# A change to a kernel

A Trainium2 kernel in raw Bass. Each change is traced through the code before it is run; then its result is given, and at the end why.

## The inputs

From the reference program:

~~~python
D_MODEL = 1024
BATCH = 1
SEQ = 512
DEPTH = 2
N_EVEN = (DEPTH + 1) // 2
N_ODD = DEPTH // 2
D_FF = 2816
MIX_WIDTH = D_MODEL
ATTN_WIDTH = MIX_WIDTH // 2
DIFF_HEADS = 4
DIFF_HEAD_DIM = ATTN_WIDTH // (2 * DIFF_HEADS)
DIFF_V_DIM = 2 * DIFF_HEAD_DIM
POOL_WIDTH = MIX_WIDTH - ATTN_WIDTH
POOL_GROUPS = 4
POOL_GROUP_DIM = POOL_WIDTH // POOL_GROUPS
POOL_WINDOWS = (2, 4, 8, 16)
EVEN_IN = 3 * ATTN_WIDTH + POOL_WIDTH
CONV_WIDTH = 3
CONV_DIM = D_MODEL
Q_BLOCK = 128
EPS = 1e-6
kernel_name = "hybrid_diffattn_pool_shortconv_macaron"
_drawn_inputs = setup_inputs
def setup_inputs(seed: int = 0) -> dict:
    key = jax.random.key(seed)
    ks = iter(jax.random.split(key, 32))
    f32 = jnp.float32
    def nrm(shape, fan_in):
        return jax.random.normal(next(ks), shape, f32) * (fan_in ** -0.5)
    def gain(shape):
        return jnp.ones(shape, f32) + 0.05 * jax.random.normal(next(ks), shape, f32)
    return {
        "x": jax.random.normal(next(ks), (BATCH, SEQ, D_MODEL), f32),
        "ffn1_norm": gain((DEPTH, D_MODEL)),
        "ffn1_w_gate": nrm((DEPTH, D_MODEL, D_FF), D_MODEL),
        "ffn1_w_up": nrm((DEPTH, D_MODEL, D_FF), D_MODEL),
        "ffn1_w_down": nrm((DEPTH, D_FF, D_MODEL), D_FF),
        "ffn2_norm": gain((DEPTH, D_MODEL)),
        "ffn2_w_gate": nrm((DEPTH, D_MODEL, D_FF), D_MODEL),
        "ffn2_w_up": nrm((DEPTH, D_MODEL, D_FF), D_MODEL),
        "ffn2_w_down": nrm((DEPTH, D_FF, D_MODEL), D_FF),
        "mix_norm": gain((DEPTH, D_MODEL)),
        "even_w_in": nrm((N_EVEN, D_MODEL, EVEN_IN), D_MODEL),
        "even_w_out": nrm((N_EVEN, MIX_WIDTH, D_MODEL), MIX_WIDTH),
        "q_gain": gain((N_EVEN, DIFF_HEAD_DIM)),
        "k_gain": gain((N_EVEN, DIFF_HEAD_DIM)),
        "subln_gain": gain((N_EVEN, DIFF_V_DIM)),
        "lambda_q1": 0.1 * jax.random.normal(next(ks), (N_EVEN, DIFF_HEAD_DIM), f32),
        "lambda_k1": 0.1 * jax.random.normal(next(ks), (N_EVEN, DIFF_HEAD_DIM), f32),
        "lambda_q2": 0.1 * jax.random.normal(next(ks), (N_EVEN, DIFF_HEAD_DIM), f32),
        "lambda_k2": 0.1 * jax.random.normal(next(ks), (N_EVEN, DIFF_HEAD_DIM), f32),
        "w_pool": nrm((N_EVEN, POOL_GROUPS, POOL_GROUP_DIM, POOL_GROUP_DIM), POOL_GROUP_DIM),
        "pool_scale": gain((N_EVEN, POOL_WIDTH)),
        "odd_w_in": nrm((N_ODD, D_MODEL, 3 * CONV_DIM), D_MODEL),
        "conv_w": nrm((N_ODD, CONV_WIDTH, CONV_DIM), CONV_WIDTH),
        "odd_w_out": nrm((N_ODD, CONV_DIM, D_MODEL), CONV_DIM),
    }
def setup_inputs(seed=0):
    import zlib
    import numpy as np
    out = dict(_drawn_inputs(seed))
    spreads = {}
    factors = {'lambda_k2': 3.644}
    for name, (base, spread) in spreads.items():
        noise = np.random.default_rng([zlib.crc32(name.encode()), seed]).standard_normal(out[name].shape)
        drawn = base * np.exp(spread * noise) if base else spread * noise
        out[name] = __import__('jax').numpy.asarray(drawn.astype(out[name].dtype))
    for name, factor in factors.items():
        out[name] = (out[name] * factor).astype(out[name].dtype)
    return out
~~~

## The kernel

This version passes the check below. Parts that the changes do not touch are left out, as marked.

~~~python
from contextlib import ExitStack
import concourse.bass as bass
from concourse import mybir
F32 = mybir.dt.float32
F32R = mybir.dt.float32r
ALU = mybir.AluOpType
ACT = mybir.ActivationFunctionType
AX_X = mybir.AxisListType.X
P = 128
D = 1024
T = 512
FF = 2816
NB = D // P
TB = T // P
FT = FF // P
HEADS = 4
HD = 64
WINDOWS = (2, 4, 8, 16)
CONV = 3
EPS = 1e-6
LAM_INIT = 0.8 - 0.6
MASKED = -1e30
RING = 4
UNIT = 8 * P
PAD = 8
DOWN_UNITS = (6, 6, 5, 5)
# ... lines 27 to 32 stand in the diff
K_BANK = POOL_BANK = 1
V_BANK = 2
SCORE_BANKS = (2, 4)
OUT_BANKS = (6, 7)
WT0, Y0, V0, Q0, K0, POOLED, WPOOL = 1, 5, 13, 17, 19, 20, 21
NORM_ROWS = 6 * NB
COL_CONV = NORM_ROWS
COL_PSCALE = COL_CONV + CONV * NB
COL_QGAIN = COL_PSCALE + HEADS
COL_KGAIN, COL_SUB, N_COLS = COL_QGAIN + 1, COL_QGAIN + 2, COL_QGAIN + 3
def build(nc, x_in, ffn1_norm, ffn1_w_gate, ffn1_w_up, ffn1_w_down, ffn2_norm, ffn2_w_gate,
# ... lines 44 to 55 left out
    with ExitStack() as ctx:
        def sb(name, shape, dt=F32):
# ... lines 58 to 60 left out
        with nc.sbuf_tensor("x_tok", [P, TB, D], F32) as x_tok:
            pass
        with nc.sbuf_tensor("sq_qk", [P, 2, T], F32) as sq_qk:
# ... lines 64 to 66 left out
        gx = sb("gx", [P, NB, 2, T], F32R)
# ... lines 68 to 70 left out
        R = sb("R", [P, T])
        acc = sb("acc", [P, T])
        gbuf = sb("gbuf", [P, PAD + T])
        zbuf = sb("zbuf", [P, PAD + T])
        ubuf = sb("ubuf", [P, T])
        sqbuf = sb("sqbuf", [P, T])
        obuf = sb("obuf", [P, T])
        probs = sb("probs", [P, 2, 2, T])
        ident = sb("ident", [P, P])
# ... lines 80 to 82 left out
        rows = sb("rows", [N_COLS, P])
        cols = sb("cols", [P, N_COLS])
# ... lines 85 to 97 left out
        lam_rows = sb("lam_rows", [P, 4, HD])
        lam_prod = sb("lam_prod", [P, 2, HD])
        lam_sum = sb("lam_sum", [P, 2])
        lam_exp = sb("lam_exp", [P, 2])
        lam_pair = sb("lam_pair", [P, 2])
        sub_gain = sb("sub_gain", [P, 1])
        ps = ctx.enter_context(nc.psum_tensor("ps", [P, 8, T], F32))
# ... lines 105 to 111 stand in the diff
         v_hi, v_ready, q_hi, q_sq, q_taken, k_sq, k_taken, u_taken,
         qk_stats, qk_ms, qk_root, qk_diag, qk_spread, k_scaled, k_hi, k_ready,
# ... lines 114 to 122 stand in the diff
                "v_hi v_ready q_hi q_sq q_taken k_sq k_taken u_taken "
                "qk_stats qk_ms qk_root qk_diag qk_spread k_scaled k_hi k_ready "
# ... lines 125 to 133 stand in the diff
            return 16 * (rnd + 1) + (16 * NB if phase in ("odd_out", "ffn3") else 0)
        def units_used(rnd, slot):
# ... lines 136 to 141 stand in the diff
            return (gbuf, zbuf)[g % 2][:, PAD:]
        block = ctx.enter_context(nc.Block())
        @block.sync
        def _(sp):
            def load(rnd, slot, *parts, first=False):
                if not first:
                    sp.wait_ge(lo_done, RING * (rnd - 1) + slot + 1)
                at = 0
                for src in parts:
                    _, blocks, n = src.shape
                    sp.dma_start(raw[:, slot, at:at + blocks * n].rearrange("p (a n) -> p a n", a=blocks),
                                 src).then_inc(raw_in[slot], 16)
                    at += blocks * n
# ... lines 155 to 160 stand in the diff
                r1 = r0 + FT // 2
                def two_tiles(i, first=False):
                    for s in range(2):
                        load(r0 + i, 2 * s, columns(w_gate[layer], (2 * i + s) * P), first=first)
# ... lines 165 to 170 stand in the diff
                    for s in range(RING):
                        load(r1 + m, s, columns(w_down[layer], m * P, DOWN_FIRST[s], DOWN_UNITS[s]))
            def out_projection(name, w):
# ... lines 174 to 179 stand in the diff
            r0 = start["even"]
            for s in range(RING):
                load(r0, s, columns(even_w_in[0], 2 * T, 2 * s, 2, T))
            for n in range(3 * HEADS):
                head, kind = divmod(n, 3)
                load(r0 + 1 + n // RING, n % RING, columns(even_w_in[0], (0, T, 3 * T)[kind] + head * P))
                if n == 2:
                    sp.wait_ge(norm_ms, 2)
                    sp.dma_start(acc[:, :].rearrange("p (g d) -> p g d", g=HEADS),
                                 w_pool[0].rearrange("g c d -> c g d")).then_inc(wpool_in, 16)
# ... lines 190 to 201 left out
        def _(pool):
# ... lines 203 to 208 left out
            pool.wait_ge(consts, 6)
            pool.affine_select(out=ident[:, :], in_=ident[:, :], compare_op=ALU.not_equal, fill=1.0,
                               base=0, pattern=[[-1, P]], channel_multiplier=1).then_inc(consts, 1)
            pool.affine_select(out=mask[:, :], in_=mask[:, :], compare_op=ALU.is_ge, fill=MASKED,
                               base=0, pattern=[[-1, P]], channel_multiplier=1).then_inc(consts, 1)
            pool.wait_ge(consts, 8)
            pool.memset(halves[0:HD, 0:1], 1.0).then_inc(consts, 1)
            pool.wait_ge(consts, 9)
            pool.memset(halves[HD:P, 1:2], 1.0).then_inc(consts, 1)
            pool.wait_ge(consts, 10)
# ... lines 219 to 224 stand in the diff
                pe.matmul(dst, lhs[0], rhs[0], start=begin, stop=False)
                pe.matmul(dst, lhs[0], rhs[1], start=False, stop=False)
                return pe.matmul(dst, lhs[1], rhs[0], start=False, stop=end)
            def weight(slot, i, n=P):
                return whi[:, slot, i * n:(i + 1) * n], wlo[:, slot, i * n:(i + 1) * n]
            def gxb(k, a=0, b=T):
                return gx[:, k, 0, a:b], gx[:, k, 1, a:b]
            def hb(k, a=0, b=T, p0=0, p1=P):
                return h[p0:p1, k, 0, a:b], h[p0:p1, k, 1, a:b]
            def column_block(rnd, slot, bank, norm=None):
                pe.wait_ge(lo_done, RING * rnd + slot + 1)
                for k in range(NB):
                    if norm is not None:
                        pe.wait_ge(gx_ready, NB * norm + k + 1)
                    last = product(ps[:, bank, :], weight(slot, k), gxb(k), k == 0, k == NB - 1)
                last.then_inc(w_used, 1)
            def stats_of_norm(r):
                pe.wait_ge(sq_added, NB * (r + 1))
                for tb in range(TB):
                    last = pe.matmul(ps[:, STAT_BANK, tb:tb + 1], acc[:, tb * P:(tb + 1) * P], ones[:, 0:1],
                                     start=True, stop=True)
                last.then_inc(norm_stats, 1)
            def spread_of_norm(r):
                pe.wait_ge(norm_diag, r + 1)
                pe.matmul(ps[:, SPREAD_BANK, :], ones[:, :], obuf[:, :], start=True,
                          stop=True).then_inc(norm_spread, 1)
            def transpose_result(m, s, first=False):
# ... lines 252 to 254 left out
                for tb in range(TB):
                    last = pe.transpose(ps[:, OUT_BANKS[s], tb * P:(tb + 1) * P],
                                        fin(s)[:, tb * P:(tb + 1) * P], ident[:, :])
                last.then_inc(outT_ps, 1)
            def ffn(f):
# ... lines 260 to 262 left out
                def two_tiles(i, first=False):
                    for s in range(2):
                        new = first and s == 0
                        if not first:
                            pe.wait_ge(up_scaled, FT * f + 2 * i + s - 1)
                        column_block(r0 + i, 2 * s, GATE_BANKS[s], phase - 1 if new else None)
                        if new:
                            stats_of_norm(phase - 1)
# ... lines 271 to 295 stand in the diff
                        down_tile(2 + s, s)
                    with pe.Fori(2, NB // 2) as i:
                        for s in range(2):
                            m = 2 * i + s
                            transpose_result(m - 2, s)
# ... lines 301 to 316 stand in the diff
                for c in range(2):
                    p0, p1 = c * HD, (c + 1) * HD
                    last = product(ps[:, SCORE_BANKS[qb % 2] + c, 0:(qb + 1) * P],
                                   hb(Q0 + hd % 2, qb * P, (qb + 1) * P, p0, p1),
                                   hb(K0, 0, (qb + 1) * P, p0, p1), True, True)
                last.then_inc(scores_ready, 1)
            def transpose_weights(hd, qb):
# ... lines 324 to 326 left out
                for kb in range(qb + 1):
                    last = pe.transpose(ps[:, STAT_BANK, kb * P:(kb + 1) * P],
                                        probs[:, qb % 2, 0, kb * P:(kb + 1) * P], ident[:, :])
                last.then_inc(wt_ps, 1)
            def even_mixer():
# ... lines 332 to 346 left out
                for st in range(HEADS + 2):
# ... lines 348 to 409 left out
                    if 0 <= prev < HEADS:
# ... lines 411 to 415 left out
                        for kb in range(TB):
                            last = product(ps[:, SPREAD_BANK, kb * P:T], hb(V0 + kb, prev * P, (prev + 1) * P),
                                           hb(WT0 + kb, kb * P, T), kb == 0, kb == TB - 1)
                        last.then_inc(o_ps, 1)
                    if cur < HEADS:
                        pe.wait_ge(k_sq, cur + 1)
                        if prev < 0:
                            pe.wait_ge(norm_ready, 2)
                        for j in range(2):
                            for tb in range(TB):
                                last = pe.matmul(ps[:, STAT_BANK, 4 * tb + 2 * j:4 * tb + 2 * j + 2],
# ... lines 427 to 441 stand in the diff
                                k = 2 * q + j
# ... lines 443 to 449 stand in the diff
                                stats_of_norm(4)
                        if first and s == 0:
                            spread_of_norm(4)
# ... lines 453 to 475 stand in the diff
            ffn(2)
            odd_mixer()
            ffn(3)
        @block.scalar
        def _(act):
            def round_unit(rnd, slot, blocks=NB, first=False, phase=None):
                act.wait_ge(raw_in[slot], loaded(rnd, phase))
                if not first:
                    act.wait_ge(w_used, units_used(rnd - 1, slot))
                act.activation(whi[:, slot, 0:blocks * P], raw[:, slot, 0:blocks * P],
# ... lines 486 to 496 stand in the diff
                act.wait_ge(ms_ready, count)
                act.activation(sd[:, :, 0:n], ms[:, :, 0:n], ACT.Sqrt).then_inc(done, 1)
            def ffn(f):
# ... lines 500 to 502 left out
                def activate(t):
                    act.wait_ge(gate_scaled, FT * f + t + 1)
                    act.activation(gbuf[:, PAD:], gbuf[:, PAD:], ACT.Silu).then_inc(silu_done, 1)
                    act.wait_ge(cols_ready, 1)
                    act.wait_ge(h_new, FT * f + t + 1)
# ... lines 508 to 521 stand in the diff
                round_unit(r1 - 1, 3, phase=name)
                activate(FT - 2)
                for s in range(RING):
                    round_unit(r1, s, DOWN_UNITS[s], phase=name)
                activate(FT - 1)
                def next_tile(m):
                    for s in range(RING):
                        round_unit(r1 + m + 1, s, DOWN_UNITS[s], phase=name)
                if f < 3:
                    with act.Fori(0, NB - 1) as m:
                        next_tile(m)
# ... lines 533 to 539 stand in the diff
                    store_result(NB - 2, 0)
                    store_result(NB - 1, 1)
                if f < 3:
                    blocks = 6 if f == 2 else NB
                    after = "odd" if f == 2 else None
                    round_unit(r1 + NB, 0, blocks, phase=after)
                    round_unit(r1 + NB, 1, blocks, phase=after)
                    residual(phase, NB - 1)
            def out_projection(name, phase):
                with act.Fori(0, NB // RING) as i:
# ... lines 550 to 558 stand in the diff
                              probs[:, s, 0, :].rearrange("p (b n) -> p b n", b=TB)).then_inc(stored[s], 16)
            def exps(hd, qb):
# ... lines 561 to 563 left out
                for c in range(2):
                    last = act.activation(probs[:, qb % 2, c, 0:(qb + 1) * P],
                                          ps[:, SCORE_BANKS[qb % 2] + c, 0:(qb + 1) * P], ACT.Exp,
                                          scale=qscale[:, qb, c:c + 1], bias=nbias[:, qb % 2, c:c + 1],
# ... lines 568 to 576 left out
            def even_mixer():
# ... lines 578 to 589 left out
                for st in range(HEADS + 2):
# ... lines 591 to 628 left out
                    if 0 <= prev < HEADS:
# ... lines 630 to 632 left out
                        act.activation(sqbuf[:, :], ps[:, SPREAD_BANK, :], ACT.Square).then_inc(o_sq, 1)
                    if cur < HEADS:
                        root(qk_ms, cur + 1, 4, qk_root)
                        act.wait_ge(pooled_new, cur + 1)
                        act.activation(h[:, POOLED, 0, :], pooled(cur), ACT.Copy).then_inc(pooled_hi, 1)
                out_projection("even_out", 2)
# ... lines 639 to 650 stand in the diff
                group(0, stats=True)
                with act.Fori(1, NB - 1) as g:
# ... lines 653 to 678 stand in the diff
            ffn(2)
            odd_mixer()
            ffn(3)
        @block.vector
        def _(dve):
            steps = [0]
            def then(instruction):
                steps[0] += 1
                instruction.then_inc(step, 1)
                dve.wait_ge(step, steps[0])
            def split_unit(rnd, slot, blocks=NB):
# ... lines 690 to 707 stand in the diff
            def clear_acc():
                then(dve.memset(acc[:, :], 0.0))
            def inverse_root(n, ms_done, root_done, count):
                a, b, c, d = rs[:, :, 0:n], nt[:, :, 0:n], ms[:, :, 0:n], sd[:, :, 0:n]
                dve.wait_ge(ms_done, count)
                dve.wait_ge(root_done, count)
# ... lines 714 to 733 left out
            def ffn(f):
# ... lines 735 to 737 left out
                def hidden(t, s):
# ... lines 739 to 746 left out
                    dve.tensor_tensor(ubuf[:, :], gbuf[:, PAD:], ubuf[:, :], ALU.mult).then_inc(h_new, 1)
                    dve.wait_ge(hhi_done, FT * f + t + 1)
                    dve.tensor_tensor(h[:, t, 1, :], ubuf[:, :], h[:, t, 0, :],
                                      ALU.subtract).then_inc(h_ready, 1)
                def two_tiles(i):
                    split_unit(r0 + i, 2)
                    split_unit(r0 + i, 3)
                    hidden(2 * i, 0)
                    split_unit(r0 + i + 1, 0)
# ... lines 756 to 768 stand in the diff
                split_unit(r1 - 1, 3)
                hidden(FT - 2, 0)
                for s in range(RING):
                    split_unit(r1, s, DOWN_UNITS[s])
                hidden(FT - 1, 1)
                clear_acc()
                def next_tile(m):
                    for s in range(RING):
                        split_unit(r1 + m + 1, s, DOWN_UNITS[s])
# ... lines 778 to 807 left out
            def out_projection(name, phase):
                with dve.Fori(0, NB // RING) as i:
                    for s in range(RING):
                        split_unit(start[name] + i + (s + 2) // RING, (s + 2) % RING)
                        residual(phase, RING * i + s, RES_BANKS[s % 2], 1.0, w_used,
                                 units_used(start[name] + i, s))
# ... lines 814 to 856 left out
            def even_mixer():
# ... lines 858 to 871 left out
                for st in range(HEADS + 2):
# ... lines 873 to 937 left out
                    if cur < HEADS:
# ... lines 939 to 946 left out
                        for c in range(2):
                            last = diagonal(sq_qk[:, c, :], rs[:, :, 2 + c:3 + c])
                        last.then_inc(qk_diag, 1)
# ... lines 950 to 953 left out
                dve.wait_ge(y_ready, HEADS)
                clear_acc()
# ... lines 956 to 977 stand in the diff
                        if j == 0:
                            dve.tensor_scalar(sqbuf[:, :], shifted, tap, None, ALU.mult).then_inc(conv_step, 1)
                        else:
                            dve.scalar_tensor_tensor(sqbuf[:, :], shifted, tap, sqbuf[:, :], ALU.mult,
                                                     ALU.add).then_inc(conv_step, 1)
                        dve.wait_ge(conv_step, 5 * g + 3 + j)
                    dve.tensor_tensor(obuf[:, :], obuf[:, :], sqbuf[:, :], ALU.mult).then_inc(conv_new, 1)
# ... lines 985 to 1016 stand in the diff
            ffn(2)
            odd_mixer()
            ffn(3)
_INS = ["x", "ffn1_norm", "ffn1_w_gate", "ffn1_w_up", "ffn1_w_down", "ffn2_norm", "ffn2_w_gate", "ffn2_w_up",
        "ffn2_w_down", "mix_norm", "even_w_in", "even_w_out", "q_gain", "k_gain", "subln_gain", "lambda_q1",
        "lambda_k1", "lambda_q2", "lambda_k2", "w_pool", "pool_scale", "odd_w_in", "conv_w", "odd_w_out"]
_OUT = ((1, T, D), "float32")
# ... lines 1024 to 1035 left out
    shape, dtype = _OUT
# ... lines 1037 to 1040 left out
~~~

## The check

Each version is built for the chip and then run in the instruction-level simulator with its race detector on. The run must end, and the outputs must be finite and agree with the reference within bounds. A version can fail by a data race, a semaphore race, a deadlock, NaN or inf, wrong values, a read of memory that it has not written, or a refusal by the build. The simulator fills memory that was never written with NaN and refuses most reads of bytes that still belong to an earlier tile. The race detector takes semaphore waits and drains, with what follows from them, as order. Queue order serves between TensorE's matmuls and transposes, except in the row-tile case below; on another engine it does not order a compute instruction's write after an earlier compute instruction's read, whatever the distance. It also counts as data races, when nothing orders them, two engines on one PSUM bank and 32-partition quadrant, reads included; two matmuls from different row tiles of one tiling mode into one bank and quadrant; and two Pool instructions in which different Q7 cores both read or both write the same 16 partitions, the cores being counted from each operand's start partition. A wait on an engine's compute instruction covers its earlier compute instructions. Most reads of SBUF or PSUM bytes last written under another tensor's name are refused, padding included.

## Change 1, to the kernel above

~~~diff
--- before.py
+++ after.py
@@ -27,6 +27,7 @@
 DOWN_FIRST = (0, 6, 12, 17)
 GATE_BANKS = (0, 2)
 RES_BANKS = (4, 5)
+GROUP_BANKS = ((0, 1, 2), (3, 6, 7))
 STAT_BANK = 6
 SPREAD_BANK = 7
 Q_BANK = U_BANK = 0
@@ -105,7 +106,7 @@
         raw_in = [sem(f"raw_in{i}") for i in range(RING)]
         x_loaded = [sem(f"x_loaded{i}") for i in range(TB)]
         stored = [sem(f"stored{i}") for i in range(2)]
-        (params_in, lam_in, wpool_in, consts, cols_ps, cols_ready, lam_sum_ready, lam_exp_ready,
+        (first_gains_in, params_in, lam_in, wpool_in, consts, cols_ps, cols_ready, lam_sum_ready, lam_exp_ready,
          hi_done, lo_done, w_used, xT_ps, x_new, xhi_done, sq_done, sq_added, gx_ready,
          norm_stats, norm_ms, norm_root, norm_diag, norm_spread, norm_ready,
          gate_scaled, up_scaled, silu_done, h_new, hhi_done, h_ready,
@@ -114,9 +115,9 @@
          scores_ready, bias_ready, exp_done, w_ready, wt_ps, wt_hi, wt_ready,
          o_ps, o_sq, o_taken, o_stats, o_ms, o_root, o_diag, o_spread, o_scaled, y_hi, y_ready,
          wpool_hi, wpool_ready, pooled_new, pooled_hi, pooled_ready, pool_ps, pool_hi, pool_ready,
-         group_taken, conv_step, conv_new, conv_hi, conv_ready, fin_ready, outT_ps, outT_copied, step) = [
+         group_taken, acc_zero, conv_step, conv_new, conv_hi, conv_ready, fin_ready, outT_ps, outT_copied, step) = [
             sem(name) for name in (
-                "params_in lam_in wpool_in consts cols_ps cols_ready lam_sum_ready lam_exp_ready "
+                "first_gains_in params_in lam_in wpool_in consts cols_ps cols_ready lam_sum_ready lam_exp_ready "
                 "hi_done lo_done w_used xT_ps x_new xhi_done sq_done sq_added gx_ready "
                 "norm_stats norm_ms norm_root norm_diag norm_spread norm_ready "
                 "gate_scaled up_scaled silu_done h_new hhi_done h_ready "
@@ -125,9 +126,10 @@
                 "scores_ready bias_ready exp_done w_ready wt_ps wt_hi wt_ready "
                 "o_ps o_sq o_taken o_stats o_ms o_root o_diag o_spread o_scaled y_hi y_ready "
                 "wpool_hi wpool_ready pooled_new pooled_hi pooled_ready pool_ps pool_hi pool_ready "
-                "group_taken conv_step conv_new conv_hi conv_ready fin_ready outT_ps outT_copied step").split()]
+                "group_taken acc_zero conv_step conv_new conv_hi conv_ready fin_ready outT_ps outT_copied step").split()]
+        FIRST_SPLITS = ((), (0,), (1,), (2,), (), (3,), (), ())
         N_CONSTS = 11
-        N_PARAMS = 11
+        N_PARAMS = 10
         def loaded(rnd, phase):
             if phase == "odd":
                 return 32 * (rnd + 1) + -16 * start["odd"]
@@ -136,6 +138,8 @@
             return RING * rnd + slot + 1
         def spread_cols(src):
             return src.unsqueeze(2).to_broadcast([P, TB, P])
+        def first_squares(m):
+            return (sqbuf, obuf)[m % 2]
         def fin(s):
             return (sqbuf, obuf)[s]
         def pooled(g):
@@ -155,6 +159,20 @@
             def columns(w, col, first_block=0, blocks=NB, width=P):
                 return w.rearrange("(c p) n -> p c n", p=P)[:, first_block:first_block + blocks,
                                                             bass.ds(col, width)]
+            def row_load(row, src, loads):
+                sp.dma_start(rows[row:row + src.shape[0], :], src).then_inc(loads, 16)
+            def parameters():
+                for r, src in ((1, mix_norm[0]), (2, ffn2_norm[0]), (3, ffn1_norm[1]), (4, mix_norm[1]),
+                               (5, ffn2_norm[1])):
+                    row_load(NB * r, src.rearrange("(c p) -> c p", p=P), params_in)
+                row_load(COL_CONV, conv_w[0].rearrange("j (c p) -> (j c) p", p=P), params_in)
+                row_load(COL_PSCALE, pool_scale[0].rearrange("(c p) -> c p", p=P), params_in)
+                for row, src in ((COL_QGAIN, q_gain), (COL_KGAIN, k_gain)):
+                    sp.dma_start(rows[row:row + 1, :].rearrange("a (c p) -> a c p", c=2),
+                                 src.unsqueeze(1).to_broadcast([1, 2, HD])).then_inc(params_in, 16)
+                row_load(COL_SUB, subln_gain, params_in)
+                for j, src in enumerate((lambda_q1, lambda_q2, lambda_k1, lambda_k2)):
+                    sp.dma_start(lam_rows[:, j, :], src.to_broadcast([P, HD])).then_inc(lam_in, 16)
             def ffn(f):
                 w_gate, w_up, w_down, layer, _ = FFNS[f]
                 r0 = start[f"ffn{f}"]
@@ -165,6 +183,7 @@
                         load(r0 + i, 2 * s + 1, columns(w_up[layer], (2 * i + s) * P), first=first)
                 if f == 0:
                     two_tiles(0, first=True)
+                    parameters()
                 with sp.Fori(1 if f == 0 else 0, FT // 2) as i:
                     two_tiles(i)
                 with sp.Fori(0, NB) as m:
@@ -174,6 +193,7 @@
                 with sp.Fori(0, NB // RING) as i:
                     for s in range(RING):
                         load(start[name] + i, s, columns(w, (RING * i + s) * P))
+            row_load(0, ffn1_norm[0].rearrange("(c p) -> c p", p=P), first_gains_in)
             for tb in range(TB):
                 sp.dma_start(x_tok[:, tb, :], x_in[0, tb * P:(tb + 1) * P, :]).then_inc(x_loaded[tb], 16)
             ffn(0)
@@ -219,6 +239,12 @@
             for t in range(max(WINDOWS)):
                 last = pool.memset(counts[:, t:t + 1], 1.0 / (t + 1))
             last.then_inc(consts, 1)
+            pool.memset(acc[:, :], 0.0).then_inc(acc_zero, 1)
+            pool.wait_ge(acc_zero, 1)
+            for m in range(NB):
+                pool.wait_ge(sq_done, m + 1)
+                pool.tensor_tensor(acc[:, :], acc[:, :], first_squares(m)[:, :], ALU.add).then_inc(sq_added, 1)
+                pool.wait_ge(sq_added, m + 1)
         @block.tensor
         def _(pe):
             def product(dst, lhs, rhs, begin, end):
@@ -271,25 +297,54 @@
                         column_block(r0 + i, 2 * s + 1, GATE_BANKS[s] + 1)
                         if new:
                             spread_of_norm(phase - 1)
-                def down_tile(m, s):
+                def first_tiles():
+                    for part in range(2):
+                        for n in range(RING):
+                            if part == 0:
+                                pe.wait_ge(lo_done, n + 1)
+                            for k in range(part * NB // 2, (part + 1) * NB // 2):
+                                if n == 0:
+                                    pe.wait_ge(gx_ready, k + 1)
+                                last = product(ps[:, n, :], weight(n, k), gxb(k), k == 0, k == NB - 1)
+                            if part == 1:
+                                last.then_inc(w_used, 1)
+                            if part == 1 and n == 0:
+                                pe.wait_ge(consts, N_CONSTS)
+                                pe.wait_ge(params_in, 16 * N_PARAMS)
+                                pe.transpose(ps[:, SPREAD_BANK, 0:N_COLS], rows[:, :],
+                                             ident[0:N_COLS, 0:N_COLS]).then_inc(cols_ps, 1)
+                                stats_of_norm(0)
+                            if part == 1 and n == 1:
+                                pe.wait_ge(cols_ready, 2)
+                                spread_of_norm(0)
+                def down_tile(m, s, first=False):
                     for q in range(RING):
                         pe.wait_ge(lo_done, RING * (r1 + m) + q + 1)
                         for j in range(DOWN_UNITS[q]):
                             k = DOWN_FIRST[q] + j
+                            if first and k == FT - 1:
+                                pe.wait_ge(h_ready, FT * (f + 1))
                             last = product(ps[:, RES_BANKS[s], :], weight(q, j), hb(k), k == 0, k == FT - 1)
                         last.then_inc(w_used, 1)
-                two_tiles(0, first=True)
+                if f == 0:
+                    first_tiles()
+                else:
+                    two_tiles(0, first=True)
                 with pe.Fori(1, FT // 2) as i:
                     two_tiles(i)
-                pe.wait_ge(h_ready, FT * (f + 1))
+                pe.wait_ge(h_ready, FT * (f + 1) - 1)
                 if f < 3:
-                    with pe.Fori(0, NB // 2) as i:
+                    pe.wait_ge(x_new, NB * phase - 1)
+                    down_tile(0, 0, first=True)
+                    pe.wait_ge(x_new, NB * phase)
+                    down_tile(1, 1)
+                    with pe.Fori(1, NB // 2) as i:
                         for s in range(2):
                             m = 2 * i + s
                             pe.wait_ge(x_new, NB * phase + m - 1)
                             down_tile(m, s)
                 else:
-                    down_tile(0, 0)
+                    down_tile(0, 0, first=True)
                     down_tile(1, 1)
                     for s in range(2):
                         transpose_result(s, s, first=True)
@@ -301,16 +356,24 @@
                             down_tile(m, s)
                     transpose_result(NB - 2, 0)
                     transpose_result(NB - 1, 1)
-            def out_projection(name, phase, blocks):
+            def out_projection(name, phase, blocks, last_ready, count):
                 r0 = start[name]
-                with pe.Fori(0, NB // RING) as i:
-                    for s in range(RING):
-                        pe.wait_ge(x_new, NB * phase + RING * i + s - 1)
-                        pe.wait_ge(lo_done, RING * (r0 + i) + s + 1)
-                        for j, k in enumerate(blocks):
-                            last = product(ps[:, RES_BANKS[s % 2], :], weight(s, k), hb(Y0 + k),
-                                           j == 0, j == NB - 1)
-                        last.then_inc(w_used, 1)
+                def part(m, js):
+                    for j in js:
+                        last = product(ps[:, RES_BANKS[m % 2], :], weight(m % RING, blocks[j]),
+                                       hb(Y0 + blocks[j]), j == 0, j == NB - 1)
+                    return last
+                for m in range(NB):
+                    pe.wait_ge(x_new, NB * phase + m - 1)
+                    pe.wait_ge(lo_done, RING * r0 + m + 1)
+                    if m < 2:
+                        part(m, range(NB - 1))
+                    else:
+                        part(m, range(NB)).then_inc(w_used, 1)
+                    if m == 1:
+                        pe.wait_ge(last_ready, count)
+                        part(0, [NB - 1]).then_inc(w_used, 1)
+                        part(1, [NB - 1]).then_inc(w_used, 1)
             def scores(hd, qb):
                 if 4 * hd + qb >= 2:
                     pe.wait_ge(exp_done, 4 * hd + qb - 1)
@@ -427,15 +490,17 @@
                                                  sq_qk[:, j, tb * P:(tb + 1) * P], halves[:, :],
                                                  start=True, stop=True)
                         last.then_inc(qk_stats, 1)
-                pe.wait_ge(y_ready, HEADS)
                 pe.wait_ge(pool_ready, HEADS)
-                out_projection("even_out", 2, range(NB))
+                pe.wait_ge(y_ready, HEADS - 1)
+                out_projection("even_out", 2, [*range(HEADS, NB), *range(HEADS)], y_ready, HEADS)
             def odd_mixer():
                 r0 = start["odd"]
                 def two_groups(i, first=False):
                     for s in range(2):
                         if not first:
                             pe.wait_ge(group_taken, 2 * i + s - 1)
+                        if first and s == 1:
+                            pe.wait_ge(norm_ready, 5)
                         for q in range(RING):
                             pe.wait_ge(lo_done, RING * (r0 + 2 * i + s) + q + 1)
                             for j in range(2):
@@ -443,7 +508,7 @@
                                 if first and s == 0:
                                     pe.wait_ge(gx_ready, 4 * NB + k + 1)
                                 for kind in range(3):
-                                    last = product(ps[:, 3 * s + kind, :], weight(q, 3 * j + kind), gxb(k),
+                                    last = product(ps[:, GROUP_BANKS[s][kind], :], weight(q, 3 * j + kind), gxb(k),
                                                    k == 0, k == NB - 1)
                             last.then_inc(w_used, 1)
                             if first and s == 0 and q == 1:
@@ -453,23 +518,20 @@
                 two_groups(0, True)
                 with pe.Fori(1, NB // 2) as i:
                     two_groups(i)
-                pe.wait_ge(conv_ready, NB)
-                out_projection("odd_out", 5, range(NB))
-            pe.wait_ge(consts, N_CONSTS)
+                pe.wait_ge(conv_ready, NB - 1)
+                out_projection("odd_out", 5, range(NB), conv_ready, NB)
+            pe.wait_ge(consts, 8)
+            pe.wait_ge(first_gains_in, 16)
+            pe.transpose(ps[:, SPREAD_BANK, 0:NB], rows[0:NB, :], ident[0:NB, 0:NB]).then_inc(cols_ps, 1)
             for tb in range(TB):
                 pe.wait_ge(x_loaded[tb], 16)
-            for m in range(NB):
-                if m >= 2:
-                    pe.wait_ge(x_new, m - 1)
-                for tb in range(TB):
-                    last = pe.transpose(ps[:, RES_BANKS[m % 2], tb * P:(tb + 1) * P],
-                                        x_tok[:, tb, m * P:(m + 1) * P], ident[:, :])
-                last.then_inc(xT_ps, 1)
-                if m == 0:
-                    pe.wait_ge(params_in, 16 * N_PARAMS)
-                    pe.transpose(ps[:, STAT_BANK, 0:N_COLS], rows[:, :],
-                                 ident[0:N_COLS, 0:N_COLS]).then_inc(cols_ps, 1)
-            pe.wait_ge(cols_ready, 1)
+                for m in range(NB):
+                    if tb == 0 and m == SPREAD_BANK:
+                        pe.wait_ge(cols_ready, 1)
+                    tile = pe.transpose(ps[:, m, tb * P:(tb + 1) * P], x_tok[:, tb, m * P:(m + 1) * P],
+                                        ident[:, :])
+                    if tb == TB - 1:
+                        tile.then_inc(xT_ps, 1)
             ffn(0)
             even_mixer()
             ffn(1)
@@ -486,11 +548,11 @@
                                ACT.Copy).then_inc(hi_done, 1)
             def residual(phase, m):
                 g = NB * phase + m
-                act.wait_ge(cols_ready, 1)
+                act.wait_ge(cols_ready, 2)
                 act.wait_ge(x_new, g + 1)
                 act.activation(gx[:, m, 0, :], x[:, m, :], ACT.Copy,
                                scale=cols[:, bass.ds(g, 1)]).then_inc(xhi_done, 1)
-                act.wait_ge(cols_ready, 1)
+                act.wait_ge(cols_ready, 2)
                 act.wait_ge(sq_added, g)
                 act.activation(sqbuf[:, :], x[:, m, :], ACT.Square).then_inc(sq_done, 1)
             def root(ms_ready, count, n, done):
@@ -508,14 +570,18 @@
                     act.activation(h[:, t, 0, :], ubuf[:, :], ACT.Copy).then_inc(hhi_done, 1)
                 name = f"ffn{f}"
                 def two_tiles(i, first=False):
-                    round_unit(r0 + i, 2, first=first, phase=name)
-                    round_unit(r0 + i, 3, first=first, phase=name)
+                    if not first:
+                        round_unit(r0 + i, 2, phase=name)
+                        round_unit(r0 + i, 3, phase=name)
                     activate(2 * i)
                     round_unit(r0 + i + 1, 0, phase=name)
                     round_unit(r0 + i + 1, 1, phase=name)
                     activate(2 * i + 1)
                 root(norm_ms, phase, 1, norm_root)
                 two_tiles(0, first=f == 0)
+                if f == 0:
+                    act.wait_ge(lam_sum_ready, 1)
+                    act.activation(lam_exp[:, :], lam_sum[:, :], ACT.Exp).then_inc(lam_exp_ready, 1)
                 with act.Fori(1, FT // 2 - 1) as i:
                     two_tiles(i)
                 round_unit(r1 - 1, 2, phase=name)
@@ -533,7 +599,10 @@
                         residual(phase, m)
                 else:
                     next_tile(0)
-                    with act.Fori(0, NB // 2 - 1) as i:
+                    for s in range(2):
+                        next_tile(s + 1)
+                        store_result(s, s, first=True)
+                    with act.Fori(1, NB // 2 - 1) as i:
                         for s in range(2):
                             next_tile(2 * i + s + 1)
                             store_result(2 * i + s, s)
@@ -550,9 +619,10 @@
                     for s in range(RING):
                         round_unit(start[name] + i + (s + 2) // RING, (s + 2) % RING, phase=name)
                         residual(phase, RING * i + s)
-            def store_result(m, s):
+            def store_result(m, s, first=False):
                 act.wait_ge(outT_ps, m + 1)
-                act.wait_ge(stored[s], 8 * m - 8 * s)
+                if not first:
+                    act.wait_ge(stored[s], 8 * m - 8 * s)
                 act.activation(probs[:, s, 0, :], ps[:, OUT_BANKS[s], :], ACT.Copy).then_inc(outT_copied, 1)
                 act.wait_ge(outT_copied, m + 1)
                 act.dma_start(out[0].rearrange("(b p) d -> p b d", p=P)[:, :, bass.ds(m * P, P)],
@@ -639,12 +709,12 @@
             def odd_mixer():
                 r0 = start["odd"]
                 def group(g, next_blocks=6, stats=False, following="odd"):
-                    round_unit(r0 + g, 2, 6, phase="odd")
-                    round_unit(r0 + g, 3, 6, phase="odd")
                     if stats:
+                        round_unit(r0, 2, 6, phase="odd")
+                        round_unit(r0, 3, 6, phase="odd")
                         root(norm_ms, 5, 1, norm_root)
-                    round_unit(r0 + g + 1, 0, next_blocks, phase=following)
-                    round_unit(r0 + g + 1, 1, next_blocks, phase=following)
+                    for slot in range(RING if following == "odd" else 2):
+                        round_unit(r0 + g + 1, slot, next_blocks, phase=following)
                     act.wait_ge(cols_ready, 1)
                     act.wait_ge(conv_new, g + 1)
                     act.activation(h[:, Y0 + g, 0, :], obuf[:, :], ACT.Copy).then_inc(conv_hi, 1)
@@ -653,26 +723,15 @@
                     group(g)
                 group(NB - 1, next_blocks=NB, following="odd_out")
                 out_projection("odd_out", 5)
-            def row_load(row, n, src):
-                act.dma_start(rows[row:row + n, :], src).then_inc(params_in, 16)
-            for r, src in enumerate((ffn1_norm[0], mix_norm[0], ffn2_norm[0], ffn1_norm[1], mix_norm[1],
-                                     ffn2_norm[1])):
-                row_load(NB * r, NB, src.rearrange("(c p) -> c p", p=P))
-            row_load(COL_CONV, CONV * NB, conv_w[0].rearrange("j (c p) -> (j c) p", p=P))
-            row_load(COL_PSCALE, HEADS, pool_scale[0].rearrange("(c p) -> c p", p=P))
-            for row, src in ((COL_QGAIN, q_gain), (COL_KGAIN, k_gain)):
-                act.dma_start(rows[row:row + 1, :].rearrange("a (c p) -> a c p", c=2),
-                               src.unsqueeze(1).to_broadcast([1, 2, HD])).then_inc(params_in, 16)
-            row_load(COL_SUB, 1, subln_gain)
-            for j, src in enumerate((lambda_q1, lambda_q2, lambda_k1, lambda_k2)):
-                act.dma_start(lam_rows[:, j, :], src.to_broadcast([P, HD])).then_inc(lam_in, 16)
             act.wait_ge(cols_ready, 1)
-            with act.Fori(0, NB) as m:
-                residual(0, m)
-            round_unit(0, 0, first=True)
-            round_unit(0, 1, first=True)
-            act.wait_ge(lam_sum_ready, 1)
-            act.activation(lam_exp[:, :], lam_sum[:, :], ACT.Exp).then_inc(lam_exp_ready, 1)
+            for m in range(NB):
+                act.wait_ge(x_new, m + 1)
+                act.activation(gx[:, m, 0, :], x[:, m, :], ACT.Copy, scale=cols[:, m:m + 1]).then_inc(xhi_done, 1)
+                for slot in FIRST_SPLITS[m]:
+                    round_unit(0, slot, first=True)
+                if m >= 2:
+                    act.wait_ge(sq_added, m - 1)
+                act.activation(first_squares(m)[:, :], x[:, m, :], ACT.Square).then_inc(sq_done, 1)
             ffn(0)
             even_mixer()
             ffn(1)
@@ -690,18 +749,18 @@
                 dve.wait_ge(hi_done, RING * rnd + slot + 1)
                 dve.tensor_tensor(wlo[:, slot, 0:blocks * P], raw[:, slot, 0:blocks * P],
                                   whi[:, slot, 0:blocks * P], ALU.subtract).then_inc(lo_done, 1)
-            def residual(phase, m, bank, coefficient, ready, count):
+            def rest_of_gx(phase, m):
                 g = NB * phase + m
-                dve.wait_ge(ready, count)
-                if phase == 0:
-                    dve.tensor_copy(x[:, m, :], ps[:, bank, :]).then_inc(x_new, 1)
-                else:
-                    dve.scalar_tensor_tensor(x[:, m, :], ps[:, bank, :], coefficient, x[:, m, :],
-                                             ALU.mult, ALU.add).then_inc(x_new, 1)
                 dve.wait_ge(xhi_done, g + 1)
                 dve.wait_ge(x_new, g + 1)
                 dve.scalar_tensor_tensor(gx[:, m, 1, :], x[:, m, :], cols[:, bass.ds(g, 1)],
                                          gx[:, m, 0, :], ALU.mult, ALU.subtract).then_inc(gx_ready, 1)
+            def residual(phase, m, bank, coefficient, ready, count):
+                g = NB * phase + m
+                dve.wait_ge(ready, count)
+                dve.scalar_tensor_tensor(x[:, m, :], ps[:, bank, :], coefficient, x[:, m, :],
+                                         ALU.mult, ALU.add).then_inc(x_new, 1)
+                rest_of_gx(phase, m)
                 dve.wait_ge(sq_done, g + 1)
                 dve.wait_ge(sq_added, g)
                 dve.tensor_tensor(acc[:, :], acc[:, :], sqbuf[:, :], ALU.add).then_inc(sq_added, 1)
@@ -756,13 +815,23 @@
                     split_unit(r0 + i + 1, 1)
                     hidden(2 * i + 1, 1)
                 norm_factors(phase - 1)
-                split_unit(r0, 2)
-                split_unit(r0, 3)
+                if f:
+                    split_unit(r0, 2)
+                    split_unit(r0, 3)
                 norm_rows(phase - 1)
                 hidden(0, 0)
                 split_unit(r0 + 1, 0)
                 split_unit(r0 + 1, 1)
                 hidden(1, 1)
+                if f == 0:
+                    dve.wait_ge(lam_in, 4 * 16)
+                    then(dve.tensor_tensor(lam_prod[:, :, :], lam_rows[:, 0:2, :], lam_rows[:, 2:4, :],
+                                           ALU.mult))
+                    dve.reduce_sum(lam_sum[:, :], lam_prod[:, :, :], AX_X).then_inc(lam_sum_ready, 1)
+                    dve.memset(lam_pair[:, 0:1], 1.0)
+                    dve.wait_ge(lam_exp_ready, 1)
+                    then(dve.tensor_tensor(lam_pair[:, 1:2], lam_exp[:, 1:2], lam_exp[:, 0:1], ALU.subtract))
+                    then(dve.tensor_scalar(lam_pair[:, 1:2], lam_pair[:, 1:2], -LAM_INIT, None, ALU.add))
                 with dve.Fori(1, FT // 2 - 1) as i:
                     two_tiles(i)
                 split_unit(r1 - 1, 2)
@@ -956,22 +1025,25 @@
                 out_projection("even_out", 2)
             def odd_mixer():
                 r0 = start["odd"]
-                def group(g, s, next_blocks=6, stats=False):
-                    split_unit(r0 + g, 2, 6)
-                    split_unit(r0 + g, 3, 6)
+                def group(g, s, next_blocks=6, stats=False, more=True):
+                    banks = GROUP_BANKS[s]
                     if stats:
+                        split_unit(r0, 2, 6)
+                        split_unit(r0, 3, 6)
                         norm_factors(4)
                     split_unit(r0 + g + 1, 0, next_blocks)
                     split_unit(r0 + g + 1, 1, next_blocks)
                     if stats:
                         norm_rows(4)
                     dve.wait_ge(w_used, units_used(r0 + g, RING - 1))
-                    dve.tensor_tensor(gbuf[:, PAD:], ps[:, 3 * s + 1, :], R[:, :], ALU.mult)
-                    dve.tensor_tensor(ubuf[:, :], ps[:, 3 * s + 2, :], R[:, :], ALU.mult).then_inc(conv_step, 1)
-                    dve.tensor_tensor(obuf[:, :], ps[:, 3 * s, :], R[:, :], ALU.mult).then_inc(group_taken, 1)
+                    dve.tensor_tensor(gbuf[:, PAD:], ps[:, banks[1], :], R[:, :], ALU.mult)
+                    dve.tensor_tensor(ubuf[:, :], ps[:, banks[2], :], R[:, :], ALU.mult).then_inc(conv_step, 1)
+                    dve.tensor_tensor(obuf[:, :], ps[:, banks[0], :], R[:, :], ALU.mult).then_inc(group_taken, 1)
                     dve.wait_ge(conv_step, 5 * g + 1)
                     dve.tensor_tensor(zbuf[:, PAD:], gbuf[:, PAD:], ubuf[:, :], ALU.mult).then_inc(conv_step, 1)
                     dve.wait_ge(conv_step, 5 * g + 2)
+                    if more:
+                        split_unit(r0 + g + 1, 2, 6)
                     for j in range(CONV):
                         shifted = zbuf[:, PAD - (CONV - 1 - j):PAD - (CONV - 1 - j) + T]
                         tap = cols[:, bass.ds(g + (COL_CONV + NB * j), 1)]
@@ -985,32 +1057,31 @@
                     dve.wait_ge(conv_hi, g + 1)
                     dve.tensor_tensor(h[:, Y0 + g, 1, :], obuf[:, :], h[:, Y0 + g, 0, :],
                                       ALU.subtract).then_inc(conv_ready, 1)
+                    if more:
+                        split_unit(r0 + g + 1, 3, 6)
                 group(0, 0, stats=True)
                 group(1, 1)
                 with dve.Fori(1, NB // 2 - 1) as i:
                     group(2 * i, 0)
                     group(2 * i + 1, 1)
                 group(NB - 2, 0)
-                group(NB - 1, 1, next_blocks=NB)
+                group(NB - 1, 1, next_blocks=NB, more=False)
                 clear_acc()
                 out_projection("odd_out", 5)
-            clear_acc()
             dve.wait_ge(cols_ps, 1)
-            dve.tensor_copy(cols[:, :], ps[:, STAT_BANK, 0:N_COLS]).then_inc(cols_ready, 1)
-            dve.wait_ge(cols_ready, 1)
-            then(dve.tensor_scalar(sub_gain[:, :], cols[:, COL_SUB:COL_SUB + 1], 1.0 - LAM_INIT, None, ALU.mult))
-            with dve.Fori(0, NB // 2) as i:
-                for s in range(2):
-                    residual(0, 2 * i + s, RES_BANKS[s], None, xT_ps, 2 * i + s + 1)
-            split_unit(0, 0)
-            split_unit(0, 1)
-            dve.wait_ge(lam_in, 4 * 16)
-            then(dve.tensor_tensor(lam_prod[:, :, :], lam_rows[:, 0:2, :], lam_rows[:, 2:4, :], ALU.mult))
-            dve.reduce_sum(lam_sum[:, :], lam_prod[:, :, :], AX_X).then_inc(lam_sum_ready, 1)
-            dve.memset(lam_pair[:, 0:1], 1.0)
-            dve.wait_ge(lam_exp_ready, 1)
-            then(dve.tensor_tensor(lam_pair[:, 1:2], lam_exp[:, 1:2], lam_exp[:, 0:1], ALU.subtract))
-            then(dve.tensor_scalar(lam_pair[:, 1:2], lam_pair[:, 1:2], -LAM_INIT, None, ALU.add))
+            dve.tensor_copy(cols[:, 0:NB], ps[:, SPREAD_BANK, 0:NB]).then_inc(cols_ready, 1)
+            for m in range(NB):
+                dve.wait_ge(xT_ps, m + 1)
+                dve.tensor_copy(x[:, m, :], ps[:, m, :]).then_inc(x_new, 1)
+                if m:
+                    rest_of_gx(0, m - 1)
+                for slot in FIRST_SPLITS[m]:
+                    split_unit(0, slot)
+            rest_of_gx(0, NB - 1)
+            dve.wait_ge(cols_ps, 2)
+            dve.tensor_copy(cols[:, NB:N_COLS], ps[:, SPREAD_BANK, NB:N_COLS]).then_inc(cols_ready, 1)
+            dve.wait_ge(cols_ready, 2)
+            dve.tensor_scalar(sub_gain[:, :], cols[:, COL_SUB:COL_SUB + 1], 1.0 - LAM_INIT, None, ALU.mult)
             ffn(0)
             even_mixer()
             ffn(1)
~~~

### Trace

1. The hunks in order.
- `GROUP_BANKS` moves odd group 1 to banks 3, 6, 7. New semaphores are `first_gains_in` and `acc_zero`; `N_PARAMS` becomes 10; `FIRST_SPLITS` and `first_squares` are added.
- Parameter DMAs move from ACT to SP, with the first gain rows alone in front.
- Pool zeroes `acc` and adds the first eight squares.
- PE gets `first_tiles` (banks 0-3) and a last-block wait in `down_tile`. `out_projection` is unrolled with its last block deferred, in banks 4 and 5. Input transposes run token block by token block into banks 0-7.
- ACT gets reordered rounding, the lambda exp moved, the first two stores without a `stored` wait, and an unrolled start.
- DVE gets `rest_of_gx`, interleaved splits, the lambda work moved, and odd splits of slots 2 and 3 moved one group earlier.

2. Names and counts. The tuple and the string both put `first_gains_in` first and `acc_zero` after `group_taken`. `params_in` receives 5 norms, conv, pscale, two gains and subln: 10 DMAs, 160, equal to `16 * N_PARAMS`. `row_load` takes `src.shape[0]`: 8, 24, 4, 1. All 79 rows are filled before the transpose of `rows[:, :]`, rows 0-7 through the earlier `first_gains_in` wait.

3. Start of PE. Is `ident` finished at `consts` 8? Pool waits 6, then the `ident` select makes 7 and the mask select 8, so yes. The first gain transpose writes bank 7. At tb=0, m=7, `pe.wait_ge(cols_ready, 1)` holds the x transpose until DVE has copied `cols[:, 0:8]`. The other banks have no reader until `xT_ps`, which rises only at tb=3.

4. First DVE/ACT/Pool loop.
- m=0: DVE copies bank 0, `x_new` 1. ACT writes gx hi, then squares into `sqbuf`.
- m=1: DVE copies, `rest_of_gx(0, 0)` waits `xhi_done` 1 and `x_new` 1, then splits slot 0 on `hi_done` 1. ACT rounds slot 0 after `x_new` 2, which precedes the split.
- m=2: ACT waits `sq_added` 1 before rewriting `sqbuf`; Pool raises it after adding square 0.
- m=5: slot 3. m=7: ACT waits `sq_added` 6, which Pool's m=5 gives, so `obuf` is free.

DVE reads `cols` after its own copy; the `xhi_done` wait descends from ACT's `cols_ready` 1 wait, so the read is ordered.

5. Pool accumulation. Memset then `acc_zero` orders the first add, and each in-place add is followed by `pool.wait_ge(sq_added, m + 1)`. Operands are in SBUF with identical partitions, so each core stays on its own rows. Can DVE's later `sq_added` increments mix with Pool's? Phase 1 DVE adds follow `sq_added >= 8`, so no. DVE's later `clear_acc` follows `norm_stats`, which follows PE's read. The first `clear_acc` on DVE is replaced, not lost.

6. `first_tiles`. Does a matmul hit a bank DVE still reads? Bank 0 waits `gx_ready` 1, after copy 0. Finishing part 0 of n=0 needs `gx_ready` 4, which DVE issues after copy 4, so banks 1-3 are free. In part 1, `gx_ready` 8 covers copy 7 before the parameter transpose enters bank 7 and stats enter bank 6. Each n has its own bank, so start flags for k=0 do not disturb another open sum; the Trainium skill's PSUM page states the flag clears bits within one bank. Spread then waits `cols_ready` 2, so the parameter read in bank 7 is over. `w_used` rises 1, 2, 3, 4 in part 1, in slot order.

7. Could that start hang? DVE's `cols_ps` 2 needs PE past part 0, which needs `lo_done` 4, split at m=5. `consts` 11 comes before Pool's adds. SP issues parameters after four wait-free loads. Stats need `sq_added` 8 from Pool; ACT then serves the root and DVE the diagonal before spread. No cycle.

8. Does anything lose the `consts` order that the early `cols_ps` carried? DVE needs constants only from `norm_factors`, after `cols_ps` 2, which follows `consts` 11. ACT's first root follows `norm_ms` from DVE. `sub_gain` loses its `then`, yet later DVE waits, such as those on `step`, cover it before the mixer.

9. Lambda. DVE reaches it after `hidden(1, 1)`, ACT after `activate(1)`; `lam_sum_ready` and `lam_exp_ready` go opposite ways in matching order. `lam_in` 64 comes from four SP DMAs. ACT's `round_unit(1, 0)` waits `w_used` 1: available.

10. `down_tile`. With `h_ready` at 22(f+1)-1, blocks 0-20 are ready; k=21 (q=3, j=4) waits for the rest. Units of round r1 are split before `hidden(FT-1)`, so neither side waits in a ring. Bank 4 waits `x_new` NB*phase-1, bank 5 NB*phase, and the Fori resumes at m=2. For f=3, `gx_ready` of norm 5 already covers the last residual's PSUM read. Stores: m=0,1 waited for 0 before, m=2 waits 16. Next tiles are 0, 1, 2, then 3-6: none missing.

11. `out_projection`. m=0 and m=1 each take seven blocks in separate banks; at m=1 the last block closes both, then `w_used` rises twice. Does m=1 need residual 0? It waits `x_new` NB*phase: no. m=2 waits NB*phase+1, and slot 2 is split before residual 0. Even order is 4-7, 0-2, then 3, with `y_ready` 3 then 4. Banks 4 and 5 also hold scores of odd qb; are ACT's exps finished? PE's own `o_ps` product of head 3 depends on those weights and precedes this in program order. The banks of the o spread stand in left-out lines; nothing printed puts them in 4 or 5.

12. Odd banks. Group 1 uses 6 and 7, just used by stats and spread of norm 4: `pe.wait_ge(norm_ready, 5)` closes both reads. Group 2 waits `group_taken` 1, group 3 waits 2, group 7 waits 6. Banks 4 and 5 stay free of groups, so the projection starting at `conv_ready` 7 cannot meet DVE's group reads.

13. Odd splits. ACT for group g rounds slots 0-3 of g+1 before waiting `conv_new`; slot 3 needs `w_used` of round g slot 3, whose low half DVE made at the end of group g-1. DVE's order is 0, 1, 2, 3, the same as `hi_done`. Group 7 does only slots 0 and 1; the projection begins at slot 2.
Does the move lose the order between the last read of `obuf` in group g and its rewrite in g+1? Split of slot 3 stands after that read, its `lo_done` lets PE finish round g+1, and DVE waits that `w_used` before rewriting. At group 7, slot 3 was split in group 6. The order survives.

14. Weighing. No printed line yields a failure. The riskiest access is group 1's write to banks 6 and 7, closed by `norm_ready` 5; next is `obuf` across groups, closed through slot 3. A small doubt remains for the unprinted spread bank in the even mixer. The forecast is a pass.

Verdict before the run: it passes the check (chance of passing: 86 in 100).

### Result

The version passed the check.

## Why change 1 passed

A near version failed with a data race:

~~~text
PsumBankConflict: PSUM bank conflict (core 0): DVE READ(ps) and the earlier PE WRITE(ps) both use PSUM bank 4, partitions 0-31, and nothing orders them: the earlier instruction is PE instruction #6222 and engine DVE is only synchronized with PE instructions through #6219.
Prior Instruction I-3779 :  PE Matmult out=[dt.float32@ps_set+2048:[[4096, 128], [1, 512]]] in=[dt.float32r@h_set+5120:[[22528, 128], [1, 512]], dt.float32r@wlo_set:[[4096, 128], [1, 128]]] start_tensor_calc=False stop_tensor_calc=False tile_size=(128, 128) tile_position=(0, 0) 
[cut]
~~~

From that version to this one:

~~~diff
--- before.py
+++ after.py
@@ -28,4 +28,5 @@
 GATE_BANKS = (0, 2)
 RES_BANKS = (4, 5)
+GROUP_BANKS = ((0, 1, 2), (3, 6, 7))
 STAT_BANK = 6
 SPREAD_BANK = 7
@@ -499,4 +500,6 @@
                         if not first:
                             pe.wait_ge(group_taken, 2 * i + s - 1)
+                        if first and s == 1:
+                            pe.wait_ge(norm_ready, 5)
                         for q in range(RING):
                             pe.wait_ge(lo_done, RING * (r0 + 2 * i + s) + q + 1)
@@ -506,5 +509,5 @@
                                     pe.wait_ge(gx_ready, 4 * NB + k + 1)
                                 for kind in range(3):
-                                    last = product(ps[:, 3 * s + kind, :], weight(q, 3 * j + kind), gxb(k),
+                                    last = product(ps[:, GROUP_BANKS[s][kind], :], weight(q, 3 * j + kind), gxb(k),
                                                    k == 0, k == NB - 1)
                             last.then_inc(w_used, 1)
@@ -1024,4 +1027,5 @@
                 r0 = start["odd"]
                 def group(g, s, next_blocks=6, stats=False, more=True):
+                    banks = GROUP_BANKS[s]
                     if stats:
                         split_unit(r0, 2, 6)
@@ -1033,7 +1037,7 @@
                         norm_rows(4)
                     dve.wait_ge(w_used, units_used(r0 + g, RING - 1))
-                    dve.tensor_tensor(gbuf[:, PAD:], ps[:, 3 * s + 1, :], R[:, :], ALU.mult)
-                    dve.tensor_tensor(ubuf[:, :], ps[:, 3 * s + 2, :], R[:, :], ALU.mult).then_inc(conv_step, 1)
-                    dve.tensor_tensor(obuf[:, :], ps[:, 3 * s, :], R[:, :], ALU.mult).then_inc(group_taken, 1)
+                    dve.tensor_tensor(gbuf[:, PAD:], ps[:, banks[1], :], R[:, :], ALU.mult)
+                    dve.tensor_tensor(ubuf[:, :], ps[:, banks[2], :], R[:, :], ALU.mult).then_inc(conv_step, 1)
+                    dve.tensor_tensor(obuf[:, :], ps[:, banks[0], :], R[:, :], ALU.mult).then_inc(group_taken, 1)
                     dve.wait_ge(conv_step, 5 * g + 1)
                     dve.tensor_tensor(zbuf[:, PAD:], gbuf[:, PAD:], ubuf[:, :], ALU.mult).then_inc(conv_step, 1)
~~~

The place most easily broken is the early start of the odd `out_projection`. PE enters it on `pe.wait_ge(conv_ready, NB - 1)`, a count of 7 that DVE gives at the end of group 6, before it reads group 7 out of PSUM. The waits on `x_new` (39, an old count) and on `lo_done` (split before those reads) add nothing.

In the near version, group 7 (s = 1) used `3 * s + kind`, banks 3, 4 and 5, while `RES_BANKS` is (4, 5). The message names the pair's PE side: output `ps_set+2048` is bank 4 (2048 / 512), `h_set+5120` is the high half of block `Y0`, and `wlo_set` at 0 is slot 0. That is the third product of projection tile 0. DVE is synchronized through #6219, likely group 7's last matmul by its `w_used` wait, and #6222 is three later. The DVE read is likely the `gbuf` product of group 7.

`GROUP_BANKS[1]` = (3, 6, 7) leaves 4 and 5 to the projection. Group 1 then meets norm 4's stats and spread banks, and `pe.wait_ge(norm_ready, 5)` holds it. The deciding rule, one bank and 32-partition quadrant for two engines only with an order, comes from the message and the Trainium skill's PSUM page.

On a chip. No chip run of this version is shown, and a pass in the simulator leaves that open.

The trace in hindsight. The forecast was right. Step 12 decided it: with banks 3, 6 and 7, "the projection starting at `conv_ready` 7 cannot meet DVE's group reads", and `norm_ready` 5 closes the new use of banks 6 and 7. Step 11 rested on left-out lines for the spread bank of the even mixer; the pass shows no conflict there in the simulator. Step 12's closing wait also relies on the `norm_ready` increment, which stands in left-out lines, and step 8 on the left-out `norm_factors`.

To carry over. When a consumer's wait is lowered by one so that a matmul phase starts before the last group is evacuated, compare the PSUM banks of that last group with the banks the new phase writes first, and if the group is moved to other banks, find the wait that ends their previous readers.
